# A change to a kernel

A Trainium2 kernel in Tile for eight cores. Each change is traced through the code before it is run; then its result is given, and at the end why.

## The inputs

From the reference program:

~~~python
D_MODEL = 1024
BATCH = 1
SEQ = 1024
DEPTH = 2
N_MIXERS = 2
BLK = 128
ROPE_THETA = 500000.0
EPS = 1e-6
NEG_INF = -1e30
DILATED_GROUPS = ((128, 1), (512, 4), (2048, 16))
A_N_GROUPS = len(DILATED_GROUPS)
A_HEAD_DIM = 128
A_HEADS = D_MODEL // A_HEAD_DIM
A_WIDTH = A_HEADS * A_HEAD_DIM
A_ROT = A_HEAD_DIM // 4
A_QKV = 3 * A_N_GROUPS * A_WIDTH
A_IN = A_QKV + A_WIDTH
B_HEADS = 8
B_HEAD_DIM = 64
B_WIDTH = B_HEADS * 2 * B_HEAD_DIM
B_ROT = B_HEAD_DIM // 4
B_IN = 4 * B_WIDTH
N_A_LAYERS = (DEPTH + 1) // 2
N_B_LAYERS = DEPTH // 2
kernel_name = "hybrid_dilated_diff_gated_trunk"
_drawn_inputs = setup_float32
def setup_float32(seed: int = 0) -> dict:
    key = jax.random.key(0)
    ks = jax.random.split(key, 10)
    f32 = jnp.float32
    x = jax.random.normal(ks[0], (BATCH, SEQ, D_MODEL), f32)
    a_norm = 1.0 + 0.02 * jax.random.normal(ks[1], (N_A_LAYERS, D_MODEL), f32)
    a_w_in = jax.random.normal(ks[2], (N_A_LAYERS, D_MODEL, A_IN), f32) * D_MODEL ** -0.5
    a_w_out = jax.random.normal(ks[3], (N_A_LAYERS, A_WIDTH, D_MODEL), f32) * A_WIDTH ** -0.5
    b_norm = 1.0 + 0.02 * jax.random.normal(ks[4], (N_B_LAYERS, D_MODEL), f32)
    b_w_in = jax.random.normal(ks[5], (N_B_LAYERS, D_MODEL, B_IN), f32) * D_MODEL ** -0.5
    b_lambda = 0.1 * jax.random.normal(ks[6], (N_B_LAYERS, 4, B_HEAD_DIM), f32)
    b_subln = 1.0 + 0.02 * jax.random.normal(ks[7], (N_B_LAYERS, 2 * B_HEAD_DIM), f32)
    b_w_out = jax.random.normal(ks[8], (N_B_LAYERS, B_WIDTH, D_MODEL), f32) * B_WIDTH ** -0.5
    final_norm = 1.0 + 0.02 * jax.random.normal(ks[9], (D_MODEL,), f32)
    return {"x": x, "a_norm": a_norm, "a_w_in": a_w_in, "a_w_out": a_w_out,
            "b_norm": b_norm, "b_w_in": b_w_in, "b_lambda": b_lambda,
            "b_subln": b_subln, "b_w_out": b_w_out, "final_norm": final_norm}
def setup_float32(seed=0):
    import zlib
    import numpy as np
    out = dict(_drawn_inputs(seed))
    spreads = {}
    factors = {'a_norm': 8.0, 'b_norm': 3.839, 'b_subln': 7.499, 'final_norm': 2.85}
    for name, (base, spread) in spreads.items():
        noise = np.random.default_rng([zlib.crc32(name.encode()), seed]).standard_normal(out[name].shape)
        drawn = base * np.exp(spread * noise) if base else spread * noise
        out[name] = __import__('jax').numpy.asarray(drawn.astype(out[name].dtype))
    for name, factor in factors.items():
        out[name] = (out[name] * factor).astype(out[name].dtype)
    return out
def setup_inputs():
    return {k: jnp.asarray(v).astype(jnp.bfloat16) for k, v in setup_float32(0).items()}
~~~

## The kernel

This version passes the check below. Parts that the changes do not touch are left out, as marked.

~~~python
import math
from contextlib import ExitStack
import ml_dtypes
import numpy as np
import concourse.bass as bass
from concourse import mybir
F16 = mybir.dt.float16
BF = mybir.dt.bfloat16
F32 = mybir.dt.float32
ACT = mybir.ActivationFunctionType
ALU = mybir.AluOpType
AX = mybir.AxisListType
GROUPS = [list(range(8))]
# ... lines 14 to 18 left out
def _rope(rot):
    inv = 1.0 / (THETA ** (np.arange(0, rot, 2, dtype=np.float32) / rot))
    ang = np.arange(1024, dtype=np.float32)[:, None] * inv[None, :].astype(np.float32)
    return np.cos(ang).T, np.sin(ang).T
def _tables():
    c, s = _rope(32)
    orders = [
        np.arange(1024),
        np.arange(1024).reshape(2, 128, 4).transpose(0, 2, 1).reshape(-1),
    ]
    ra = np.zeros((32, 2, 2, 1024), np.float16)
    for i, o in enumerate(orders):
# ... lines 31 to 34 left out
    c, s = _rope(16)
    rb = np.zeros((128, 2, 1024), np.float16)
    rb[:, 0] = 1.0
    for h in (0, 64):
        rb[h:h + 8, 0] = c
        rb[h + 8:h + 16, 0] = c
        rb[h:h + 8, 1] = -s
        rb[h + 8:h + 16, 1] = s
    return ra, rb
def _masks():
    q = np.arange(128)[:, None]
    k = np.arange(128)[None, :]
    same = k % 4 == q % 4
    m = np.zeros((128, 6, 128), np.float32)
    m[:, 0] = -1e30
    m[:, 1] = m[:, 3] = np.where(k <= q, 0, -1e30)
    m[:, 2] = np.where(k >= q, 0, -1e30)
    m[:, 4] = np.where(same, 0, -1e30)
    m[:, 5] = np.where(same & (k <= q), 0, -1e30)
    return m
def _perms():
    p = np.arange(128)
    e = np.zeros((128, 2, 4, 128), np.float32)
    for i in range(4):
        e[p, 0, i, 32 * i + p // 4] = 1
        e[p, 1, i, 4 * (p % 32) + i] = 1
    s = np.zeros((128, 2, 4), np.float32)
    s[p, 0, p % 4] = 1
    s[p, 1, p // 32] = 1
    return e, s
def kernel(tc, ins, outs):
    nc = tc.nc
    pe, dve, act, pool, sp = nc.tensor, nc.vector, nc.scalar, nc.gpsimd, nc.sync
    ra_np, rb_np = _tables()
    ra_d = nc.inline_tensor(ra_np, name="rope_a")
    rb_d = nc.inline_tensor(rb_np, name="rope_b")
    mk_d = nc.inline_tensor(_masks().astype(ml_dtypes.bfloat16), name="masks")
# ... lines 72 to 77 stand in the diff
    pid = sp.partition_id()
    with ExitStack() as es:
# ... lines 80 to 85 stand in the diff
        xv = ins["x"][0].rearrange("(h r t) d -> r t h d", h=2, r=8)
        for ch in range(2):
            sp.dma_start(out=x_own[ch * 64:(ch + 1) * 64, :, :],
                         in_=xv[bass.ds(pid, 1), :, :, ch * 512:(ch + 1) * 512].rearrange("o t h f -> (o t) h f"))
        ident = cst.tile([128, 128], F16, name="ident")
        identb = cst.tile([128, 128], BF, name="identb")
        pairs = cst.tile([128, 128], F32, name="pairs")
        masks = cst.tile([128, 6, 128], BF, name="masks")
        g_a = cst.tile([128, 8], BF, name="g_a")
        g_b = cst.tile([128, 8], BF, name="g_b")
        nhalf = cst.tile([128, 1], F32, name="nhalf")
        pool.memset(nhalf[:], -0.5)
# ... lines 98 to 103 stand in the diff
            sp.dma_start(out=w_a[:, :, s, :],
                         in_=wsrc[:, :, s, bass.ds(pid, 1), :].rearrange("p c h d -> p c (h d)"))
        ra = cst.tile([32, 2, 2, 1024], F16, name="ra")
        rb = cst.tile([128, 2, 1024], F16, name="rb")
        load_wa(0)
        load_wa(1)
        w_b = cst.tile([128, 8, 4, 128], BF, name="w_b")
        wbsrc = ins["b_w_in"][0].rearrange("(c p) (s h d) -> p c s h d", p=128, s=4, h=8)
# ... lines 112 to 121 stand in the diff
        dve.tensor_copy(g_af[:], g_a[:])
# ... lines 123 to 128 stand in the diff
            act.activation(jk[:], x, ACT.Square, scale=1.0 / 32, accum_out=msq[:])
            pp = bank("c", (128, 1), name="pp")
            pe.matmul(pp[:], pairs[:], msq[:], start=True, stop=True)
            rs = cst.tile([128, 1], F32, name=nm + "r")
            dve.tensor_scalar(rs[:], pp[:], EPS, None, op0=ALU.add)
            rq = cst.tile([128, 1], F32, name=nm + "q")
            pool.tensor_tensor(rq[:], rs[:], nhalf[:], op=ALU.pow)
            return rq
        def norm_T(x, rq, gf, dst, nm):
            xn = wk.tile([128, 512], F16, name="xn")
            dve.tensor_scalar(xn[:], x, rq[:], None, op0=ALU.mult)
            tp = bank("c", (128, 4, 2, 64), F16, name="tp")
            for k in range(4):
                pe.transpose(tp[:, k, :, :].rearrange("p a b -> p (a b)"), xn[:, k * 128:(k + 1) * 128], ident[:])
            hm = cst.tile([128, 8, 64], F16, name=nm + "h")
            dve.tensor_tensor(hm[:].rearrange("p (a k) t -> p a k t", a=2), tp[:].rearrange("p k a t -> p a k t"),
                              gf[:].rearrange("p (a k) -> p a k", a=2).unsqueeze(3).to_broadcast([128, 2, 4, 64]), op=ALU.mult)
            with tc.collective(replica_groups=GROUPS, shared_outs=[dst[:, 0:4], dst[:, 4:8]], sems=2) as cc:
                inc = [cc.remote_dma_broadcast_einops(dst[:, 4 * i:4 * i + 4], hm[:, 4 * i:4 * i + 4], remote_sem=cc.sems[i],
                                                      repeat="R p c f -> S p c R f") for i in range(2)]
# ... lines 149 to 156 stand in the diff
                sp.dma_start(out=ra[:], in_=ra_d[:, :, :, :])
                sp.dma_start(out=identb[:], in_=idb_d[:, :])
                sp.dma_start(out=pmove[:], in_=pe_d[:, :, :, :])
                sp.dma_start(out=ppick[:], in_=ps_d[:, :, :])
                load_wa(3)
                load_wa(4)
                sp.dma_start(out=masks[:], in_=mk_d[:, :, :])
                for s in (6, 7, 2, 5, 8, 9):
# ... lines 165 to 177 stand in the diff
        qT = [cst.tile([128, 1024], F16, name=f"qT{g}") for g in range(3)]
# ... lines 179 to 188 stand in the diff
                i, o = p[:].rearrange("p (m r) -> p r m", r=4), dst[:, sl].rearrange("p (r m) -> p r m", r=4)
            act.activation(o, i, ACT.Copy, scale=SA if t == 0 else 1.0)
            tab = ra[:, min(g, 1), :, sl]
            sw = wk.tile([32, 512], F16, name="sw")
            dve.stream_shuffle(sw[:], dst[0:32, sl], swapA)
            u = wk.tile([32, 512], F16, name="u")
            t2 = wk.tile([32, 512], F16, name="t2")
            dve.tensor_tensor(u[:], dst[0:32, sl], tab[:, 0, :], op=ALU.mult)
            dve.tensor_tensor(t2[:], sw[:], tab[:, 1, :], op=ALU.mult)
            dve.tensor_tensor(dst[0:32, sl], u[:], t2[:], op=ALU.add)
        own = [cst.tile([128, 2, 2, 4], F32, name=f"own{h}") for h in range(2)]
        s12 = [cst.tile([128, 2, 2, 4], F32, name=f"s12{h}") for h in range(2)]
        Ps = {}
        def scores(g, h):
            P = wk.tile([128, 4, 256], F16, name="P", bufs=5)
            Ps[g, h] = P
            mk = masks[:, 4:6, :] if g == 2 else masks[:, 2:4, :]
            def nmax(n, w=1):
                return own[h][:, 0, 0, n:n + w] if g == 0 else s12[h][:, 0, g - 1, n:n + w]
            def total(n):
                return own[h][:, 0, 1, n:n + 1] if g == 0 else s12[h][:, 1, g - 1, n:n + 1]
            def query(n):
                return qT[g][:, (h * 4 + n) * 128:(h * 4 + n + 1) * 128]
            k4 = kT[g][:].rearrange("p (h n m) -> p n h m", h=2, n=4)
            if h == 0 and g > 0:
                sc = bank("b", (128, 4, 128), name="sc")
                pe.matmul(sc[:], identb[:], mk[:, 1, :].unsqueeze(1).to_broadcast([128, 4, 128]), start=True, stop=False, skip_group_check=True)
                for n in range(4):
                    pe.matmul(sc[:, n, :], query(n), k4[:, n, 0, :], start=False, stop=n == 3, skip_group_check=True)
                dve.tensor_reduce(nmax(0, 4), sc[:], axis=AX.X, op=ALU.max, negate=True)
                for n in range(4):
                    act.activation(P[:, n, 128:256], sc[:, n, :], ACT.Exp, bias=nmax(n), accum_out=total(n))
                return
            for n0 in range(0, 4, 2):
                sc = bank("b", (128, 2, 256), name="sc")
                m2 = flat(mk).unsqueeze(1).to_broadcast([128, 2, 256])
                edge = g == 0 and h == 0 and n0 == 0
                pe.matmul(sc[:], identb[:], m2, start=True, stop=False, skip_group_check=True)
                for i in range(2):
                    n = n0 + i
                    if g == 0:
                        k0 = (h * 4 + n - 1) * 128
                        if edge and i == 0:
                            pe.matmul(sc[:, i, :], query(n), kT[0][:, 0:128].unsqueeze(1).to_broadcast([128, 2, 128]), start=False, stop=i == 1, skip_group_check=True)
                        else:
                            pe.matmul(sc[:, i, :], query(n), kT[0][:, k0:k0 + 256], start=False, stop=i == 1, skip_group_check=True)
                    else:
                        pe.matmul(sc[:, i, :], query(n), k4[:, n, :, :], start=False, stop=i == 1, skip_group_check=True)
# ... lines 237 to 241 left out
                for i in range(2):
                    n = n0 + i
                    lo = 128 if edge and i == 0 else 0
                    act.activation(P[:, n, lo:256], sc[:, i, lo:256], ACT.Exp, bias=nmax(n), accum_out=total(n))
        e12 = [cst.tile([128, 2, 4], F32, name=f"e12{h}") for h in range(2)]
        oth = [cst.tile([128, 2, 2, 4], F32, name=f"oth{h}") for h in range(2)]
        def reorder(h, L):
            X = wk.tile([128, 4, 2, 4], F32, name="X")
            dve.tensor_tensor(X[:], own[h][:, L].rearrange("p k n -> p n k").unsqueeze(3).to_broadcast([128, 4, 2, 4]),
                              ppick[:, L].unsqueeze(1).unsqueeze(1).to_broadcast([128, 4, 2, 4]), op=ALU.mult)
            pq = bank("c", (128, 2, 4), name="pq")
            for i in range(4):
                pe.matmul(pq[:], pmove[:, L, i, :], X[:, i], start=i == 0, stop=i == 3)
            act.copy(oth[h][:, 1 - L], pq[:])
        def stats12(h):
            o = own[h]
            dve.tensor_tensor(o[:, 1, 0, :], s12[h][:, 0, 0, :], s12[h][:, 0, 1, :], op=ALU.min)
            for g in range(2):
                dve.tensor_tensor(e12[h][:, g, :], o[:, 1, 0, :], s12[h][:, 0, g, :], op=ALU.subtract)
            act.activation(e12[h][:], e12[h][:], ACT.Exp)
            f = wk.tile([128, 2, 4], F32, name="f12")
            dve.tensor_tensor(f[:], e12[h][:], s12[h][:, 1, :, :], op=ALU.mult)
            dve.tensor_tensor(o[:, 1, 1, :], f[:, 0, :], f[:, 1, :], op=ALU.add)
            reorder(h, 1)
        def weights(h):
            o, ot = own[h], oth[h]
            M = wk.tile([128, 2, 4], F32, name="M")
            dve.tensor_tensor(M[:], o[:, :, 0, :], ot[:, :, 0, :], op=ALU.min)
            e = wk.tile([128, 2, 2, 4], F32, name="e")
            dve.tensor_tensor(e[:, 0], M[:], o[:, :, 0, :], op=ALU.subtract)
            dve.tensor_tensor(e[:, 1], M[:], ot[:, :, 0, :], op=ALU.subtract)
            act.activation(e[:], e[:], ACT.Exp)
            f = wk.tile([128, 2, 2, 4], F32, name="f")
            dve.tensor_tensor(f[:, 0], e[:, 0], o[:, :, 1, :], op=ALU.mult)
            dve.tensor_tensor(f[:, 1], e[:, 1], ot[:, :, 1, :], op=ALU.mult)
            den = wk.tile([128, 2, 4], F32, name="den")
            dve.tensor_tensor(den[:], f[:, 0], f[:, 1], op=ALU.add)
            dve.reciprocal(den[:], den[:])
            w = cst.tile([128, 3, 4], F32, name=f"wt{h}")
            w12 = wk.tile([128, 4], F32, name="w12")
            dve.tensor_tensor(w[:, 0, :], e[:, 0, 0, :], den[:, 0, :], op=ALU.mult)
# ... lines 283 to 324 stand in the diff
            dve.tensor_tensor(Uw[:], Us[g, h][:], w[:, g, :].unsqueeze(2).to_broadcast([128, 4, 128]), op=ALU.mult)
            return Uw
        def merge(h, Uw):
            Y = bank("c", name="Y")
            for g in range(3):
                for n in range(4):
                    o = Y[:, n * 128:(n + 1) * 128] if g == 0 else Y[:].rearrange("p (m r) -> p r m", r=4)[:, n]
                    pe.matmul(o, Uw[g][:, n, :], ident[:], start=g == 0 and n == 0, stop=g == 2 and n == 3, skip_group_check=True)
            dve.scalar_tensor_tensor(flat(yT[:, h]), sz[:, h * 512:(h + 1) * 512], 0.5, Y[:], op0=ALU.mult, op1=ALU.mult)
        def exchange(src, h, name):
            dst = cst.tile([128, 8, 64], F16, name=name, tag=f"y{h}")
            with tc.collective(replica_groups=GROUPS, shared_outs=[dst[:]], sems=1) as cc:
# ... lines 337 to 386 stand in the diff
            hm = st["hm", 0]
            after(w_b[0:1, 0, :, 0:1].rearrange("p s o -> p (s o)"), hm[0:1, 0, 0:4])
            for s in range(4):
                sp.dma_start(out=w_b[:, :, s, :],
# ... lines 391 to 400 stand in the diff
        ls = cst.tile([128, 2], F32, name="ls")
        dve.tensor_reduce(ls[:], lt[:], axis=AX.X, op=ALU.add)
        act.activation(ls[:], ls[:], ACT.Exp)
        nlam = cst.tile([128, 1], F32, name="nlam")
        dve.tensor_tensor(nlam[:], ls[:, 1:2], ls[:, 0:1], op=ALU.subtract)
# ... lines 406 to 412 stand in the diff
        kB = cst.tile([128, 1024], F16, name="kB")
# ... lines 414 to 421 stand in the diff
            if ev[0] % 2:
# ... lines 423 to 431 stand in the diff
            dve.stream_shuffle(sw[:], raw[:], swapB)
            u = wk.tile([128, 512], F16, name="uB", tag="u")
            t2 = wk.tile([128, 512], F16, name="t2B", tag="t2")
            dve.tensor_tensor(u[:], raw[:], rb[:, 0, sl], op=ALU.mult)
            dve.tensor_tensor(t2[:], sw[:], rb[:, 1, sl], op=ALU.mult)
            if t == 0:
                dve.tensor_tensor(qz[0:64, 0, sl], u[0:64, :], t2[0:64, :], op=ALU.add)
# ... lines 439 to 452 stand in the diff
            dve.scalar_tensor_tensor(t3[:], th[:], 1.0, p[:], op0=ALU.add, op1=ALU.mult)
            pool.tensor_scalar(szb[:, n * 512:(n + 1) * 512], t3[:], sub2[:], None, op0=ALU.mult)
        nmb = cst.tile([128, 8, 2], F32, name="nmb")
        ssb = cst.tile([128, 8, 2], F32, name="ssb")
        yB = cst.tile([128, 2, 8, 64], F16, name="yB")
        Pbs, O = {}, {}
        def S(i):
            nk = (i + 1) * 128
            nb = 1 if nk <= 512 else 2
            for s in range(2):
                bks = [bank("ba"[s if nb == 2 else 0], name="scb") for _ in range(nb)]
                if nb == 2:
                    mx = wk.tile([128, 2], F32, name="mx", bufs=4)
                    sp2 = wk.tile([128, 2], F32, name="sp2", bufs=4)
                rq = qz[:, s, i * 128:(i + 1) * 128]
                for j in range(nb):
                    w = min(512, nk - j * 512)
                    d0 = w - 128
                    if j == nb - 1:
                        if d0 > 0:
                            pe.matmul(bks[j][:, 0:d0], rq, kB[:, j * 512:j * 512 + d0], start=True, stop=True)
                        pe.matmul(bks[j][:, d0:w], identb[:], masks[:, 1, :], start=True, stop=False)
                        pe.matmul(bks[j][:, d0:w], rq, kB[:, j * 512 + d0:j * 512 + w], start=False, stop=True)
                    else:
                        pe.matmul(bks[j][:, 0:w], rq, kB[:, j * 512:j * 512 + w], start=True, stop=True)
                    dve.tensor_reduce((mx[:, j:j + 1] if nb == 2 else nmb[:, i, s:s + 1]), bks[j][:, 0:w],
                                      axis=AX.X, op=ALU.max, negate=True)
                if nb == 2:
                    dve.tensor_tensor(nmb[:, i, s:s + 1], mx[:, 0:1], mx[:, 1:2], op=ALU.min)
                Pb = wk.tile([128, 1024], F16, name="Pb", tag="P", bufs=5)
                for j in range(nb):
                    w = min(512, nk - j * 512)
                    act.activation(Pb[:, j * 512:j * 512 + w], bks[j][:, 0:w], ACT.Exp, bias=nmb[:, i, s:s + 1],
                                   accum_out=(sp2[:, j:j + 1] if nb == 2 else ssb[:, i, s:s + 1]))
                if nb == 2:
                    dve.tensor_tensor(ssb[:, i, s:s + 1], sp2[:, 0:1], sp2[:, 1:2], op=ALU.add)
                Pbs[i, s] = Pb
        def T(i):
            rc = wk.tile([128, 2], F32, name="rc", bufs=3)
            dve.reciprocal(rc[:], ssb[:, i, :])
            dgs = wk.tile([128, 2, 128], F16, name="dgs", bufs=3)
            dve.tensor_scalar(dgs[:, 0, :], ident[:], rc[:, 0:1], None, op0=ALU.mult)
            dve.tensor_scalar(dgs[:, 1, :], ident[:], rc[:, 1:2], nlam[:], op0=ALU.mult, op1=ALU.mult)
            h, ii = i // 4, i % 4
            if ii == 0:
                O[h] = bank("d", (128, 4, 128), name="OB")
            for j0 in range(0, i + 1, 4):
                nb = min(4, i + 1 - j0)
                at = bank("c", (128, 4, 128), name="at")
                for j in range(nb):
                    sl = slice((j0 + j) * 128, (j0 + j + 1) * 128)
                    pe.matmul(at[:, j, :], Pbs[i, 0][:, sl], dgs[:, 0, :], start=True, stop=False)
                    pe.matmul(at[:, j, :], Pbs[i, 1][:, sl], dgs[:, 1, :], start=False, stop=True)
                aT = wk.tile([128, 4, 128], F16, name="aT", bufs=4)
                evac(aT[:, 0:nb, :], at[:, 0:nb, :])
                for j in range(nb):
                    pe.matmul(O[h][:, ii, :], aT[:, j, :], vB[:, j0 + j, :], start=(j0 + j == 0), stop=(j0 + j == i))
        mo = cst.tile([128, 8], F32, name="mo")
        ro = cst.tile([128, 8], F32, name="ro")
        def N(i):
            h, ii = i // 4, i % 4
            jk = wk.tile([128, 512], BF, name="jk")
            act.activation(jk[:, 0:128], O[h][:, ii, :], ACT.Square, scale=128 ** -0.5, accum_out=mo[:, i:i + 1])
            pool.tensor_scalar(mo[:, i:i + 1], mo[:, i:i + 1], EPS, None, op0=ALU.add)
            pool.tensor_tensor(ro[:, i:i + 1], mo[:, i:i + 1], nhalf[:], op=ALU.pow)
            on = wk.tile([128, 128], F16, name="on")
            dve.tensor_scalar(on[:], O[h][:, ii, :], ro[:, i:i + 1], None, op0=ALU.mult)
            tp = bank("c", (128, 128), F16, name="tpo")
# ... lines 521 to 589 stand in the diff
~~~

## The check

Each version is built for the chip and then run in the instruction-level simulator with its race detector on. The run must end, and the outputs must be finite and agree with the reference within bounds. A version can fail by a data race, a semaphore race, a deadlock, NaN or inf, wrong values, a read of memory that it has not written, or a refusal by the build. The simulator fills memory that was never written with NaN and refuses most reads of bytes that still belong to an earlier tile. Tile gives a tile its slot at its first write; tiles of one tag take their slots in the order in which the code first writes them, while other ready work may be reordered; a deadlock over slots is found when the kernel is built. The race detector takes semaphore waits and drains, with what follows from them, as order. Queue order serves between TensorE's matmuls and transposes, except in the row-tile case below; on another engine it does not order a compute instruction's write after an earlier compute instruction's read, whatever the distance. It also counts as data races, when nothing orders them, two engines on one PSUM bank and 32-partition quadrant, reads included; two matmuls from different row tiles of one tiling mode into one bank and quadrant; and two Pool instructions in which different Q7 cores both read or both write the same 16 partitions, the cores being counted from each operand's start partition. A wait on an engine's compute instruction covers its earlier compute instructions. Most reads of SBUF or PSUM bytes last written under another tensor's name are refused, padding included.

## Change 1, to the kernel above

~~~diff
--- before.py
+++ after.py
@@ -72,6 +72,7 @@
     id_d = nc.inline_tensor(np.eye(128, dtype=np.float16), name="ident16")
     idb_d = nc.inline_tensor(np.eye(128).astype(ml_dtypes.bfloat16), name="identb")
     pr_d = nc.inline_tensor(np.tile(np.eye(64), (2, 2)).astype(np.float32), name="pairs")
+    idf_d = nc.inline_tensor(np.eye(128, dtype=np.float32), name="ident32")
     pe_np, ps_np = _perms()
     pe_d = nc.inline_tensor(pe_np, name="perm_move")
     ps_d = nc.inline_tensor(ps_np, name="perm_pick")
@@ -80,6 +81,7 @@
         cst = es.enter_context(tc.sbuf_pool(name="cst", bufs=1))
         wk = es.enter_context(tc.sbuf_pool(name="wk", bufs=2))
         ps = es.enter_context(tc.psum_pool(name="ps", bufs=2))
+        es.enter_context(tc.manual_schedule(engines={mybir.EngineType.PE}))
         def bank(tag, shape=(128, 512), dt=F32, name=None):
             return ps.tile(list(shape), dt, name=name or f"ps_{tag}", tag=tag)
         x_own = cst.tile([128, 2, 512], BF, name="x_own")
@@ -98,6 +100,13 @@
         act.dma_start(out=pairs[:], in_=pr_d[:, :])
         act.dma_start(out=ident[:], in_=id_d[:, :])
         act.dma_start(out=g_a[:], in_=ins["a_norm"][0].rearrange("(c p) -> p c", p=128))
+        subln = cst.tile([128, 1], BF, name="subln")
+        lamp = cst.tile([128, 256], BF, name="lamp")
+        act.dma_start(out=subln[:], in_=ins["b_subln"][0].rearrange("(p o) -> p o", o=1))
+        act.dma_start(out=lamp[:], in_=ins["b_lambda"][0].flatten().partition_broadcast(128))
+        act.dma_start(out=g_b[:], in_=ins["b_norm"][0].rearrange("(c p) -> p c", p=128))
+        zeros = cst.tile([128, 512], F16, name="zeros")
+        dve.memset(zeros[:], 0.0)
         w_a = cst.tile([128, 8, 10, 128], BF, name="w_a")
         wsrc = ins["a_w_in"][0].rearrange("(c p) (s h d) -> p c s h d", p=128, s=10, h=8)
         def load_wa(s):
@@ -112,10 +121,9 @@
         w_oa = cst.tile([128, 8, 1024], BF, name="w_oa")
         w_ob = cst.tile([128, 8, 1024], BF, name="w_ob")
         fn = cst.tile([128, 512], BF, name="fn")
-        subln = cst.tile([128, 1], BF, name="subln")
+        identf = cst.tile([128, 128], F32, name="identf")
         pmove = cst.tile([128, 2, 4, 128], F32, name="pmove")
         ppick = cst.tile([128, 2, 4], F32, name="ppick")
-        lamp = cst.tile([128, 256], BF, name="lamp")
         def after(dst, src):
             dve.tensor_copy(dst, src)
         g_af = cst.tile([128, 8], F32, name="g_af")
@@ -123,6 +131,10 @@
         g_bf = cst.tile([128, 8], F32, name="g_bf")
         hA = [cst.tile([128, 8, 8, 64], F16, name=f"hA{h}", tag=f"h{h}") for h in range(2)]
         hB = [cst.tile([128, 8, 8, 64], F16, name=f"hB{h}") for h in range(2)]
+        def warm(n):
+            wb = bank("d", name="warm")
+            for _ in range(n):
+                pe.matmul(wb[:, 0:256], ident[:], zeros[:, 0:256], start=True, stop=True)
         def rstd(x, nm):
             msq = cst.tile([128, 1], F32, name=nm + "m")
             jk = wk.tile([128, 512], BF, name="jk")
@@ -149,8 +161,10 @@
                 for i in range(2):
                     cc.wait_inc(cc.sems[i], inc[i], acquire=[dst[:, 4 * i:4 * i + 4]])
             return hm
+        warm(12)
         for h in range(2):
             rq = rstd(x_own[:, h, :], f"xa{h}")
+            warm(4)
             hm = norm_T(x_own[:, h, :], rq, g_af, hA[h], f"xa{h}")
             if h == 0:
                 after(w_a[0:1, 0, 2:10, 0:1].rearrange("p s o -> p (s o)"), hm[0:1, 0, 0:8])
@@ -165,13 +179,17 @@
                     load_wa(s)
                 after(w_oa[0:1, 0, 0:1], hm[0:1, 0, 0:1])
                 sp.dma_start(out=w_oa[:], in_=ins["a_w_out"][0].rearrange("(c p) d -> p c d", p=128))
-                sp.dma_start(out=g_b[:], in_=ins["b_norm"][0].rearrange("(c p) -> p c", p=128))
+                after(identf[0:1, 0:1], hm[0:1, 0, 0:1])
+                sp.dma_start(out=identf[:], in_=idf_d[:, :])
+        warm(8)
         pool.tensor_copy(g_bf[:], g_b[:])
         def flat(t):
             return t.rearrange("p a b -> p (a b)")
-        def proj_T(w, s, hx):
+        def proj_T(w, s, hx, mid=None):
             p = bank("a")
             for c in range(8):
+                if c == 4 and mid:
+                    mid()
                 pe.matmul(p[:], w[:, c, s, :], flat(hx[:, c, :, :]), start=c == 0, stop=c == 7)
             return p
         SA = 128 ** -0.5
@@ -179,10 +197,10 @@
         kT = [cst.tile([128, 1024], F16, name=f"kT{g}") for g in range(3)]
         vv = [cst.tile([128, 8, 128], F16, name=f"v{g}") for g in range(3)]
         swapA = [(i + 16) % 32 for i in range(32)]
-        def qk(g, t, h):
+        def qk(g, t, h, mid=None):
             dst = (qT, kT)[t][g]
             sl = slice(h * 512, (h + 1) * 512)
-            p = proj_T(w_a, g * 3 + t, hA[h])
+            p = proj_T(w_a, g * 3 + t, hA[h], mid)
             if g == 0:
                 i, o = p[:], dst[:, sl]
             else:
@@ -283,42 +301,51 @@
             dve.tensor_tensor(w12[:], e[:, 0, 1, :], den[:, 1, :], op=ALU.mult)
             dve.tensor_tensor(w[:, 1:3, :], e12[h][:], w12[:].unsqueeze(1).to_broadcast([128, 2, 4]), op=ALU.mult)
             return w
-        def vproj(g, h):
+        def vproj(g, h, mid=None):
             p = bank("a", (128, 4, 128))
             for n in range(4):
+                if n == 2 and mid:
+                    mid()
                 for c in range(8):
                     hc = flat(hA[h][:, c, :, :])
                     l = hc[:, n * 128:(n + 1) * 128] if g == 0 else hc.rearrange("p (m r) -> p r m", r=4)[:, n]
                     pe.matmul(p[:, n, :], l, w_a[:, c, g * 3 + 2, :], start=c == 0, stop=c == 7)
             act.copy(vv[g][:, h * 4:h * 4 + 4, :], p[:])
         sz = cst.tile([128, 1024], F32, name="sz")
-        def gate(h):
-            p = proj_T(w_a, 9, hA[h])
+        def gate(h, mid=None):
+            p = proj_T(w_a, 9, hA[h], mid)
             th = wk.tile([128, 512], F32, name="th", bufs=1)
             act.activation(th[:], p[:], ACT.Tanh, scale=0.5)
             dve.scalar_tensor_tensor(sz[:, h * 512:(h + 1) * 512], th[:], 1.0, p[:], op0=ALU.add, op1=ALU.mult)
         Us = {}
-        def values(g, h):
-            P = Ps[g, h]
-            blocks = []
+        def blocks(g, h):
+            out = []
             for n in range(4):
                 if h == 1 or (g == 0 and n > 0):
-                    blocks.append((n, 0))
-                blocks.append((n, 1))
+                    out.append((n, 0))
+                out.append((n, 1))
+            return out
+        PTs = {}
+        def flip(g, h):
+            P = Ps[g, h]
+            bl = blocks(g, h)
             pt = bank("c", (128, 8, 128), F16, name="pt")
-            PT = wk.tile([128, 8, 128], F16, name="PT", bufs=2)
-            for i, (n, j) in enumerate(blocks):
+            PT = wk.tile([128, 8, 128], F16, name="PT", bufs=3)
+            PTs[g, h] = PT
+            for i, (n, j) in enumerate(bl):
                 pe.transpose(pt[:, i, :], P[:, n, j * 128:(j + 1) * 128], ident[:])
-            m = len(blocks) // 2
+            m = len(bl) // 2
             act.copy(PT[:, 0:m, :], pt[:, 0:m, :])
-            dve.tensor_copy(PT[:, m:len(blocks), :], pt[:, m:len(blocks), :])
+            dve.tensor_copy(PT[:, m:len(bl), :], pt[:, m:len(bl), :])
+        def values(g, h):
+            bl = blocks(g, h)
             U = bank("d", (128, 4, 128), name="U")
             Us[g, h] = U
-            for i, (n, j) in enumerate(blocks):
+            for i, (n, j) in enumerate(bl):
                 cur = h * 4 + n
                 kb = cur if j else cur - (1 if g == 0 else 4)
-                first = j == 0 or (n, 0) not in blocks
-                pe.matmul(U[:, n, :], PT[:, i, :], vv[g][:, kb, :], start=first, stop=j == 1)
+                first = j == 0 or (n, 0) not in bl
+                pe.matmul(U[:, n, :], PTs[g, h][:, i, :], vv[g][:, kb, :], start=first, stop=j == 1)
         yT = cst.tile([128, 2, 8, 64], F16, name="yT")
         def weighted(g, h, w):
             Uw = wk.tile([128, 4, 128], F16, name="Uw", bufs=3)
@@ -337,50 +364,60 @@
                 inc = cc.remote_dma_broadcast_einops(dst[:], src[:, h], remote_sem=cc.sems[0], rearrange="R p S f -> S p R f")
                 cc.wait_inc(cc.sems[0], inc, acquire=[dst[:]])
             return dst
-        def outproj(y, w, resid, xo):
+        def outproj(y, w, ident_, resid):
             p = bank("a", name="po")
+            pe.matmul(p[:], ident_[:], resid, start=True, stop=False, skip_group_check=True)
             for c in range(8):
                 for ch in range(2):
-                    pe.matmul(p[ch * 64:(ch + 1) * 64, :], y[:, c, :], w[:, c, ch * 512:(ch + 1) * 512], start=c == 0, stop=c == 7)
-            dve.tensor_tensor(xo, p[:], resid, op=ALU.add)
+                    pe.matmul(p[ch * 64:(ch + 1) * 64, :], y[:, c, :], w[:, c, ch * 512:(ch + 1) * 512],
+                              start=False, stop=c == 7, skip_group_check=True)
+            return p
         x1 = cst.tile([128, 2, 512], F32, name="x1")
-        def half_A(h, hook):
-            qk(0, 0, h)
-            qk(0, 1, h)
+        def half_A(h, hook, tail):
+            qk(0, 0, h, lambda: hook(-2))
+            qk(0, 1, h, lambda: hook(-1))
             qk(1, 0, h)
-            scores(0, h)
-            qk(1, 1, h)
+            qk(1, 1, h, lambda: scores(0, h))
             hook(0)
-            qk(2, 0, h)
-            scores(1, h)
-            reorder(h, 0)
-            hook(1)
-            qk(2, 1, h)
+            qk(2, 0, h, lambda: hook(1))
+            def mid():
+                scores(1, h)
+                reorder(h, 0)
+            qk(2, 1, h, mid)
+            hook(2)
             vproj(0, h)
-            hook(2)
-            scores(2, h)
-            vproj(1, h)
-            values(0, h)
+            vproj(1, h, lambda: scores(2, h))
+            flip(0, h)
+            vproj(2, h, lambda: values(0, h))
+            flip(1, h)
             stats12(h)
-            vproj(2, h)
-            w = weights(h)
-            values(1, h)
-            Uw = [weighted(0, h, w)]
-            gate(h)
-            Uw.append(weighted(1, h, w))
-            values(2, h)
-            Uw.append(weighted(2, h, w))
-            merge(h, Uw)
-            return exchange(yT, h, f"y2{h}")
+            def mid2():
+                st["w", h] = weights(h)
+                values(1, h)
+                flip(2, h)
+                st["Uw", h] = [weighted(0, h, st["w", h]), weighted(1, h, st["w", h])]
+            gate(h, mid2)
+            tail()
+        def tail_A(h, stage):
+            if stage == 0:
+                values(2, h)
+                st["Uw", h].append(weighted(2, h, st["w", h]))
+            else:
+                merge(h, st["Uw", h])
+                st["y2", h] = exchange(yT, h, f"y2{h}")
         st = {}
         def link(h, stage):
             if stage == 0:
-                outproj(st["y2", h], w_oa, x_own[:, h, :], x1[:, h, :])
+                st["po", h] = outproj(st["y2", h], w_oa, identb, x_own[:, h, :])
+                dve.tensor_copy(x1[:, h, :], st["po", h][:])
             elif stage == 1:
-                st["rq", h] = rstd(x1[:, h, :], f"xb{h}")
+                st["rq", h] = rstd(st["po", h][:], f"xb{h}")
             else:
                 st["hm", h] = norm_T(x1[:, h, :], st["rq", h], g_bf, hB[h], f"xb{h}")
         def hook1(stage):
+            if stage < 0:
+                tail_A(0, stage + 2)
+                return
             link(0, stage)
             if stage < 2:
                 return
@@ -391,10 +428,8 @@
                              in_=wbsrc[:, :, s, bass.ds(pid, 1), :].rearrange("p c h d -> p c (h d)"))
             after(rb[0:1, 0, 0:1], hm[0:1, 0, 0:1])
             sp.dma_start(out=rb[:], in_=rb_d[:, :, :])
-            sp.dma_start(out=subln[:], in_=ins["b_subln"][0].rearrange("(p o) -> p o", o=1))
-            sp.dma_start(out=lamp[:], in_=ins["b_lambda"][0].flatten().partition_broadcast(128))
-        st["y2", 0] = half_A(0, lambda stage: None)
-        st["y2", 1] = half_A(1, hook1)
+        half_A(0, lambda stage: None, lambda: None)
+        half_A(1, hook1, lambda: tail_A(1, 0))
         lt = cst.tile([128, 2, 64], F32, name="lt")
         l4 = lamp[:].rearrange("p (a b d) -> p a b d", a=2, b=2)
         dve.tensor_tensor(lt[:], l4[:, :, 0, :], l4[:, :, 1, :], op=ALU.mult)
@@ -406,7 +441,6 @@
         dve.tensor_scalar(nlam[:], nlam[:], -LAM_INIT, None, op0=ALU.add)
         sub2 = cst.tile([128, 1], F32, name="sub2")
         dve.tensor_scalar(sub2[:], subln[:], (1.0 - LAM_INIT) * 0.5, None, op0=ALU.mult)
-        x2 = cst.tile([128, 2, 512], F32, name="x2", tag="sz")
         qz = cst.tile([128, 2, 1024], F16, name="qz")
         pool.memset(qz[64:128, 0, :], 0.0)
         pool.memset(qz[0:64, 1, :], 0.0)
@@ -414,8 +448,8 @@
         vB = cst.tile([128, 8, 128], F16, name="vB")
         szb = cst.tile([128, 1024], F16, name="szb")
         swapB = [(i ^ 8) if i < 16 else i for i in range(32)]
-        def proj_B(s, n):
-            return proj_T(w_b, s, hB[n])
+        def proj_B(s, n, mid=None):
+            return proj_T(w_b, s, hB[n], mid)
         ev = [0]
         def evac(dst, src):
             ev[0] += 1
@@ -423,9 +457,9 @@
                 dve.tensor_copy(dst, src)
             else:
                 act.copy(dst, src)
-        def qk_B(t, n):
+        def qk_B(t, n, mid=None):
             sl = slice(n * 512, (n + 1) * 512)
-            p = proj_B(t, n)
+            p = proj_B(t, n, mid)
             raw = wk.tile([128, 512], F16, name="rawB", bufs=3)
             act.activation(raw[:], p[:], ACT.Copy, scale=0.125 if t == 0 else 1.0)
             sw = wk.tile([128, 512], F16, name="swB", tag="sw")
@@ -439,14 +473,16 @@
                 dve.tensor_tensor(qz[64:128, 1, sl], u[64:128, :], t2[64:128, :], op=ALU.add)
             else:
                 dve.tensor_tensor(kB[:, sl], u[:], t2[:], op=ALU.add)
-        def v_B(n):
+        def v_B(n, mid=None):
             p = bank("a", (128, 4, 128))
             for nn in range(4):
+                if nn == 2 and mid:
+                    mid()
                 for c in range(8):
                     pe.matmul(p[:, nn, :], flat(hB[n][:, c, 2 * nn:2 * nn + 2, :]), w_b[:, c, 2, :], start=c == 0, stop=c == 7)
             act.copy(vB[:, n * 4:n * 4 + 4, :], p[:])
-        def z_B(n):
-            p = proj_B(3, n)
+        def z_B(n, mid=None):
+            p = proj_B(3, n, mid)
             th = wk.tile([128, 512], F32, name="th", bufs=1)
             act.activation(th[:], p[:], ACT.Tanh, scale=0.5)
             t3 = wk.tile([128, 512], F32, name="t3", bufs=1)
@@ -521,69 +557,77 @@
             pe.transpose(tp[:], on[:], ident[:])
             dve.tensor_tensor(yB[:, h, 2 * ii:2 * ii + 2, :].rearrange("p a b -> p (a b)"), tp[:],
                               szb[:, i * 128:(i + 1) * 128], op=ALU.mult)
-        oall = [cst.tile([128, 8, 512], BF, name=f"oall{h}", tag=f"h{h}") for h in range(2)]
+        oall = [cst.tile([128, 2, 8, 256], BF, name=f"oall{h}", tag=f"h{h}") for h in range(2)]
         def finish(h, stage):
             if stage == 0:
                 st["y3", h] = exchange(yB, h, f"y3{h}")
                 return
             if stage == 1:
-                outproj(st["y3", h], w_ob, x1[:, h, :], x2[:, h, :])
+                st["po", h] = outproj(st["y3", h], w_ob, identf, x1[:, h, :])
                 return
-            rq = rstd(x2[:, h, :], f"xc{h}")
+            p = st["po", h]
+            rq = rstd(p[:], f"xc{h}")
             ob = wk.tile([128, 512], BF, name="ob", tag="xn")
-            dve.scalar_tensor_tensor(ob[:], x2[:, h, :], rq[:], fn[:], op0=ALU.mult, op1=ALU.mult)
-            with tc.collective(replica_groups=GROUPS, shared_outs=[oall[h][:]], sems=1) as cc:
-                inc = cc.remote_dma_broadcast_einops(oall[h][:], ob[:], remote_sem=cc.sems[0], repeat="R p f -> S p R f")
-                cc.wait_inc(cc.sems[0], inc, acquire=[oall[h][:]])
-            for ch in range(2):
-                (sp, act)[ch].dma_start(
-                    out=outs[0][0, h * 512:(h + 1) * 512, ch * 512:(ch + 1) * 512].rearrange("(r t) f -> t r f", r=8),
-                    in_=oall[h][ch * 64:(ch + 1) * 64, :, :])
-        with tc.manual_schedule(engines={mybir.EngineType.PE}):
-            qk_B(0, 0)
-            qk_B(1, 0)
-            v_B(0)
-            link(1, 0)
-            z_B(0)
-            link(1, 1)
-            S(0)
-            S(1)
+            with tc.collective(replica_groups=GROUPS, shared_outs=[oall[h][:, i] for i in range(2)], sems=2) as cc:
+                inc = []
+                for i in range(2):
+                    sl = slice(i * 256, (i + 1) * 256)
+                    dve.scalar_tensor_tensor(ob[:, sl], p[:, sl], rq[:], fn[:, sl], op0=ALU.mult, op1=ALU.mult)
+                    inc.append(cc.remote_dma_broadcast_einops(oall[h][:, i], ob[:, sl], remote_sem=cc.sems[i], repeat="R p f -> S p R f"))
+                for i in range(2):
+                    cc.wait_inc(cc.sems[i], inc[i], acquire=[oall[h][:, i]])
+            for i in range(2):
+                for ch in range(2):
+                    lo = ch * 512 + i * 256
+                    (sp, act)[ch].dma_start(
+                        out=outs[0][0, h * 512:(h + 1) * 512, lo:lo + 256].rearrange("(r t) f -> t r f", r=8),
+                        in_=oall[h][ch * 64:(ch + 1) * 64, i, :, :])
+        qk_B(0, 0, lambda: tail_A(1, 1))
+        qk_B(1, 0)
+        link(1, 0)
+        v_B(0, lambda: link(1, 1))
+        S(0)
+        def mid():
             link(1, 2)
             hm = st["hm", 1]
             after(w_ob[0:1, 0, 0:1], hm[0:1, 0, 0:1])
             sp.dma_start(out=w_ob[:], in_=ins["b_w_out"][0].rearrange("(c p) d -> p c d", p=128))
             for ch in range(2):
+                after(fn[ch * 64:ch * 64 + 1, 0:1], hm[ch * 64:ch * 64 + 1, 0, 0:1])
                 sp.dma_start(out=fn[ch * 64:(ch + 1) * 64, :],
                              in_=ins["final_norm"][ch * 512:(ch + 1) * 512].partition_broadcast(64))
-            T(0)
-            S(2)
-            T(1)
-            S(3)
-            N(0)
-            T(2)
-            N(1)
-            qk_B(0, 1)
-            T(3)
-            N(2)
-            qk_B(1, 1)
-            N(3)
-            finish(0, 0)
-            v_B(1)
-            S(4)
-            z_B(1)
-            S(5)
-            T(4)
-            finish(0, 1)
-            S(6)
-            N(4)
-            T(5)
-            finish(0, 2)
-            S(7)
-            N(5)
-            T(6)
-            N(6)
-            T(7)
-            N(7)
-            finish(1, 0)
-            finish(1, 1)
-            finish(1, 2)
+        z_B(0, mid)
+        S(1)
+        T(0)
+        S(2)
+        T(1)
+        N(0)
+        S(3)
+        qk_B(0, 1)
+        T(2)
+        N(1)
+        qk_B(1, 1)
+        T(3)
+        N(2)
+        v_B(1)
+        N(3)
+        finish(0, 0)
+        z_B(1)
+        S(4)
+        S(5)
+        finish(0, 1)
+        T(4)
+        finish(0, 2)
+        S(6)
+        N(4)
+        T(5)
+        S(7)
+        N(5)
+        T(6)
+        N(6)
+        T(7)
+        N(7)
+        warm(12)
+        finish(1, 0)
+        finish(1, 1)
+        finish(1, 2)
~~~

### Trace

1. The diff in order.
 - `idf_d` is a new float32 identity constant.
 - `manual_schedule` for PE now covers the whole kernel.
 - `subln`, `lamp` and `g_b` load early on ACT's queue. `zeros` (F16) and `identf` (F32) are new tiles.
 - `warm` writes a PSUM tile of tag "d".
 - `proj_T`, `qk`, `gate`, `vproj` and the B projections take a `mid` callback.
 - `values` splits into `flip` (tag "c", PT bufs 3) and `values` (tag "d").
 - `outproj` adds the residual through an identity matmul and returns its "a" bank. `x2` goes.
 - `half_A` is reordered and its end moves to `tail_A`.
 - `oall` becomes [128,2,8,256], sent in two halves with two semaphores.
 - The B schedule is reordered, with guards before the `fn` loads.

2. Space in SBUF, in bytes per partition, small tiles padded to 32.
 - Constants: `w_a` 20480, `w_oa` and `w_ob` 32768, `w_b` 8192, `hA` and `hB` 32768, `ra` 8192, `rb` 4096, `qT`/`kT`/`vv` 18432, `x1`, `sz`, `qz` and `pmove` 16384. The remaining 1 to 2 KiB tiles (`x_own`, `masks`, `zeros`, `fn`, four `hm`, `yT`, two y tags, `kB`, `vB`, `szb`, `yB`) are 22784. Then 512 each for `pairs`, `lamp`, `identf` and `lt`, 256 each for `ident` and `identb`, and 896 for small tiles beside 576 for the rstd tiles. `cst` comes to about 167.6 thousand.
 - `wk`: P 10240, PT 6144, five tags at 2048, aT 4096, Uw and rawB 6144, th and t3 4096, dgs 1536, on 512, small ones 1120. That is 44128.
 - The sum is about 211,680 against about 208 KiB. It fits with about 1.3 KB left. The Trainium skill's SBUF page gives 208 KiB as what remains after the descriptor scratch.

3. Do the early names have writers? `subln`, `lamp` and `g_b` are each written whole by `act.dma_start` under the same names, before `g_bf`, `lt` and `sub2` read them. `zeros` is filled by `dve.memset(zeros[:], 0.0)` and `ident` by DMA, so the first `warm(12)` reads written bytes. `identf` gets a one-element `after`, then the whole load. Its first read is in `finish(0, 1)`.

4. Tag "d" has two banks. With PE in code order, can it block itself?
 - The warm tiles have no readers and end with their matmuls.
 - Half 0: U0 in `vproj(2)`, U1 in `mid2`. `values(2,0)` needs U0's slot, released by `weighted(0,0)`, which `mid2` writes earlier.
 - Half 1: `values(0,1)` needs U1 (read by `weighted(1,0)`), `values(1,1)` needs U2 (read by `weighted(2,0)` in hook(-2)), `values(2,1)` needs the first U of the half, read in `mid2`.
 - O[0] and O[1] follow `weighted(1,1)` and `weighted(2,1)`. The final `warm(12)` takes O[0]'s slot, last read in `N(3)`.
 - Each release depends only on earlier PE work.

5. Tag "a", two banks, with a held `po`.
 - In half 1 `link(0,0)` fills `po`. `qk(2,0)` takes the other bank, and its `mid` runs `rstd(st["po", h][:])`, the last read. `qk(2,1)` then takes `po`'s slot.
 - In B, `po` of `link(1,0)` stands beside `v_B(0)`, whose mid runs `link(1,1)`, and `z_B(0)` follows.
 - `finish(0,1)` to `finish(0,2)` has only `T(4)` between, which uses "c" and "d". `S(6)`, needing two "a" banks, comes after.
 - No mid allocates "a", and every outer `p` is first written at c = 0 or n = 0, before its mid. No cycle.

6. Tags "b" and "c". Each `sc` is drained by DVE and ACT without later PE. `pp`, `tp`, `pq`, `pt` and `Y` are consumed by work that needs no later matmul. `S(4)` to `S(7)` hold at most two banks per tag.

7. SBUF rotations.
 - P, five slots: S(0), S(1) hold 4; T(0) frees 2; S(2) then S(3) never exceed 4; S(4), S(5) hold 4; T(4) comes before S(6) and T(5) before S(7).
 - PT, three slots: flips 0, 1, 2 of half 0, then `flip(0,1)` follows `values(0,0)`.
 - Uw, three slots: `weighted(0,1)` follows `merge(0)` in hook(-1).

8. Producers before consumers in `half_A`. `scores(0)` follows both g=0 projections. `scores(1)` and `reorder(h,0)` sit in `qk(2,1)`, after `qk(1,1)`. `scores(2)` sits in `vproj(1)`, after both g=2 projections. `values(0)` in `vproj(2)` follows `vproj(0)` and `flip(0)`. `stats12` precedes `weights`. `values(2)` runs after `vproj(2)`. Hook numbers -2 and -1 become stages 0 and 1 through `stage + 2`.

9. `outproj` accumulation. Does `start=False` add to the residual? `pe.matmul(p[:], ident_[:], resid, start=True, ...)` covers 128 partitions by 512 columns, so all bits of that bank are cleared and then set. The 64-row outputs then add. The Trainium skill's PSUM page says a matmul without the first flag adds where the bit is set. Operands pair as BF with BF in A (`identb`, `x_own`) and F32 with F32 in finish (`identf`, `x1`). The two 64-partition outputs are different column tiles with K = 128, so no two row tiles meet. Interleaved mids write other banks and clear no bits here.

10. Two readers of `po`: `dve.tensor_copy(x1...)` and ACT's Square. Both are tile accesses to one bank, and Tile puts same-bank pairs of different engines in order. In finish, the DVE multiplies read `rq`, which itself descends from the Square. Each multiply has one PSUM tensor, with `fn` and `rq` in SBUF.

11. The split output. `oall[h][:, i]` is [128,8,256], `ob[:, sl]` is [128,256], and the pattern R p f to p R f matches. Semaphore i goes with `inc[i]`, as in `norm_T`. The final DMA reads [64,8,256] into columns `lo:lo+256`, with lo = 0, 256, 512, 768. Tag `h{h}` keeps 8192 bytes, and `gate(h)` is the last reader of `hA[h]`. DVE work inside the collective block is new, but it depends only on earlier results.

12. `x2`'s removal leaves `sz` alone in its tag, and `merge(1)`, now in `qk_B(0,0)`, reads `sz` under its own name. `after(fn[64:65...])` starts input and output both at partition 64. `link(1,2)` in `z_B(0)` follows `link(1,1)`, and `w_ob` and `fn` are loaded long before finish.

13. No step produced a fault. The riskiest new access is the residual matmul under the 64-row accumulations, closed by its full-bank `start=True`. Next come the held "a" banks, closed by `rstd` running in the next projection's mid. The remaining doubt is the narrow SBUF margin and the compute inside the collective block. The forecast is a pass.

Verdict before the run: it passes the check (chance of passing: 77 in 100).

### Result

The version passed the check.

## Why change 1 passed

A near version deadlocked:

~~~text
concourse.bass_interp.DeadlockException: Deadlock detected!
Tile scb_1591 (needed by I-1596, InstMatmult from kernel.py::509) is waiting for a slot of tag 'a' of pool 'ps' (bufs=2); all of that tag's slots are held by po_1557, scb_1590.
If the tiles on a line above must be live at the same time, raise bufs= for their tag or give some of them another tag.
Core 0, ins I-1597, InstMatmult from kernel.py::510 deadlocked waiting for instruction I-1596, InstMatmult from kernel.py::509 to start in instruction I-1597
Core 0, ins I-1598, InstMatmult from kernel.py::511 deadlocked waiting for instruction I-1596, InstMatmult from kernel.py::509 to start in instruction I-1598
[cut]
~~~

From that version to this one:

~~~diff
--- before.py
+++ after.py
@@ -616,10 +616,10 @@
         S(4)
         S(5)
+        finish(0, 1)
         T(4)
-        finish(0, 1)
+        finish(0, 2)
         S(6)
         N(4)
         T(5)
-        finish(0, 2)
         S(7)
         N(5)
~~~

The easiest place to break was the residual bank that `outproj` now returns. `finish(0, 1)` fills `po` in tag "a", which has two slots. Its last readers are in `finish(0, 2)`: the Square in `rstd`, then the multiplies by `rq`. `rq` needs `pe.matmul(pp[:], pairs[:], msq[:], ...)`, and `manual_schedule` keeps TensorE in code order. So `po` cannot be released before PE reaches that matmul.

For i from 4 to 7, `S(i)` has `nb` of 2, and `bank("ba"[s if nb == 2 else 0], name="scb")` with s = 1 takes both "a" slots.

The passing order is `finish(0, 1)`, `T(4)`, `finish(0, 2)`, `S(6)`. `T(4)` uses only tags "c" and "d", so `po` is released first.

The near version left `S(6)`, `N(4)` and `T(5)` between the two finish stages. Its message lists `po_1557` and `scb_1590` as the holders while `scb_1591` waits, needed by I-1596. That is the second s = 1 bank of `S(6)`: only `S` names a bank `scb`, and `S(6)` is the only `S(i)` between the two finish stages there. The freeing matmul stood behind it on PE. The slot count comes from the message; the order comes from the code.

The build found that deadlock, so it gave no program. The simulator pass says nothing about a chip.

The trace in hindsight. The forecast was right. Step 5 decided it: only `T(4)` stands between `finish(0, 1)` and `finish(0, 2)`, with `S(6)` and its two "a" banks after. The near message bears this out.

Step 2 has two false components. Its listed 1 to 2 KiB tiles "are 22784": the tiles it names add up to 22016. "896 for small tiles" should be 1088, beside the 576 for the `rstd` tiles. The components as printed add up to 168,128; with the two corrected, `cst` is 167,552 bytes, which agrees with the printed "about 167.6 thousand". With 44,128 for `wk` the sum is 211,680, leaving about 1,200.

Step 13 credits the held banks to "`rstd` running in the next projection's mid"; for `finish(0, 1)` the line is `finish(0, 2)` before `S(6)`, as step 5 said.

The result settles both doubts of step 13: the narrow space and the DVE work inside the collective block.

To carry over. When a change keeps a PSUM bank live across stages and PE runs in code order, check which tiles of that tag are first written between the fill and the last read, and whether that read itself waits for a later matmul.
